# A change to a kernel

A Trainium2 kernel in Tile for eight cores. Each change is traced through the code before it is run; then its result is given, and at the end why.

## The inputs

From the reference program:

~~~python
D_MODEL = 2048
BATCH = 1
SEQ = 256
DEPTH = 1
HEAD_DIM = 128
A_HEADS = 12
DILATED_PATTERNS = ((128, 1), (512, 4), (2048, 16))
B_HEADS = 8
M_HEADS = 4
M_HEAD_DIM = 256
MEM_LEN = 256
A_WIDTH = A_HEADS * HEAD_DIM
B_WIDTH = B_HEADS * HEAD_DIM
M_WIDTH = M_HEADS * M_HEAD_DIM
N_BRANCH = 3
BLK = 128
REL_BUCKETS = 32
REL_MAX_DIST = 2048
EPS = 1e-6
IN_WIDTHS = (A_WIDTH, A_WIDTH, A_WIDTH, A_WIDTH,
             B_WIDTH, B_WIDTH, B_WIDTH, B_WIDTH, B_HEADS,
             M_WIDTH, M_WIDTH, N_BRANCH * D_MODEL)
IN_COLS = 4 * A_WIDTH + 4 * B_WIDTH + B_HEADS + 2 * M_WIDTH + N_BRANCH * D_MODEL
kernel_name = "hybrid_gated_dilated_fox_memory_block"
_drawn_inputs = setup_float32
def setup_float32(seed: int = 0) -> dict:
    key = jax.random.key(0)
    ks = jax.random.split(key, 20)
    f32 = jnp.float32
    def gain(k, shape):
        return 1.0 + 0.02 * jax.random.normal(k, shape, f32)
    return {
        "x": jax.random.normal(ks[0], (BATCH, SEQ, D_MODEL), f32),
        "mem": jax.random.normal(ks[1], (BATCH, MEM_LEN, D_MODEL), f32),
        "norm_g": gain(ks[2], (DEPTH, D_MODEL)),
        "mem_norm_g": gain(ks[3], (DEPTH, D_MODEL)),
        "w_in": jax.random.normal(ks[4], (DEPTH, D_MODEL, IN_COLS), f32) * D_MODEL ** -0.5,
        "b_forget": jnp.linspace(2.0, 6.0, B_HEADS, dtype=f32)[None]
                    + 0.1 * jax.random.normal(ks[5], (DEPTH, B_HEADS), f32),
        "b_gate": 0.02 * jax.random.normal(ks[6], (DEPTH, N_BRANCH, D_MODEL), f32),
        "rel_bias": 0.1 * jax.random.normal(ks[7], (REL_BUCKETS, A_HEADS), f32),
        "q_norm_a": gain(ks[8], (DEPTH, HEAD_DIM)),
        "k_norm_a": gain(ks[9], (DEPTH, HEAD_DIM)),
        "q_norm_b": gain(ks[10], (DEPTH, HEAD_DIM)),
        "k_norm_b": gain(ks[11], (DEPTH, HEAD_DIM)),
        "q_norm_m": gain(ks[12], (DEPTH, M_HEAD_DIM)),
        "k_norm_m": gain(ks[13], (DEPTH, M_HEAD_DIM)),
        "w_mem_kv": jax.random.normal(ks[14], (DEPTH, D_MODEL, 2 * M_WIDTH), f32) * D_MODEL ** -0.5,
        "w_proj_a": jax.random.normal(ks[15], (DEPTH, A_WIDTH, D_MODEL), f32) * A_WIDTH ** -0.5,
        "w_proj_b": jax.random.normal(ks[16], (DEPTH, B_WIDTH, D_MODEL), f32) * B_WIDTH ** -0.5,
        "w_proj_m": jax.random.normal(ks[17], (DEPTH, M_WIDTH, D_MODEL), f32) * M_WIDTH ** -0.5,
        "w_out": jax.random.normal(ks[18], (DEPTH, D_MODEL, D_MODEL), f32) * D_MODEL ** -0.5,
    }
def setup_float32(seed=0):
    import zlib
    import numpy as np
    out = dict(_drawn_inputs(seed))
    spreads = {}
    factors = {'norm_g': 8.0,
     'mem_norm_g': 8.0,
     'b_gate': 8.0,
     'rel_bias': 8.0,
     'q_norm_a': 8.0,
     'k_norm_a': 8.0,
     'q_norm_b': 8.0,
     'k_norm_b': 8.0,
     'q_norm_m': 8.0,
     'k_norm_m': 8.0}
    for name, (base, spread) in spreads.items():
        noise = np.random.default_rng([zlib.crc32(name.encode()), seed]).standard_normal(out[name].shape)
        drawn = base * np.exp(spread * noise) if base else spread * noise
        out[name] = __import__('jax').numpy.asarray(drawn.astype(out[name].dtype))
    for name, factor in factors.items():
        out[name] = (out[name] * factor).astype(out[name].dtype)
    return out
def setup_inputs():
    return {k: jnp.asarray(v).astype(jnp.bfloat16) for k, v in setup_float32(0).items()}
~~~

## The kernel

This version passes the check below. Parts that the changes do not touch are left out, as marked.

~~~python
import math
import numpy as np
import ml_dtypes
from concourse import bass, mybir
from concourse.masks import make_identity
from concourse.replica_groups import get_cc_xor_peer_info
BF = mybir.dt.bfloat16
HF = mybir.dt.float16
F32 = mybir.dt.float32
ALU = mybir.AluOpType
ACTF = mybir.ActivationFunctionType
AX = mybir.AxisListType
GROUPS = [list(range(8))]
NEG = -1.0e30
MASK = -60000.0
EPS = 1e-6
KT = 16
def input_shard_spec():
    return {}
def _bias_basis():
    d = 255 - np.arange(512)
    dc = np.maximum(d, 1).astype(np.float32)
    large = 16 + (np.log(dc / np.float32(16)) / np.float32(math.log(128)) * 16).astype(np.int32)
    bucket = np.where(d < 16, np.maximum(d, 0), np.minimum(large, 31))
    m = ((d >= 0) & (d <= 128)).astype(int) + ((d >= 0) & (d % 4 == 0)) + ((d >= 0) & (d % 16 == 0))
    out = np.zeros((34, 512), np.float32)
    for y in range(512):
        if m[y] > 0:
            out[bucket[y], y] = 1.0
    ln = np.where(m > 0, np.log(np.maximum(m, 1)), NEG).astype(np.float32)
    hi = ln.astype(ml_dtypes.bfloat16).astype(np.float32)
    out[32] = hi
    out[33] = np.where(m > 0, ln - hi, 0.0)
    return out.astype(ml_dtypes.bfloat16)
def kernel(tc, ins, outs):
    nc = tc.nc
# ... lines 37 to 39 left out
    p = pid // 2
    x, mem = ins["x"][0], ins["mem"][0]
    w_in, w_kv = ins["w_in"][0], ins["w_mem_kv"][0]
    def inline(name, arr):
        return nc.inline_tensor(arr.view(np.uint8), name=name).bitcast(BF)
    oh_d = inline("c_oh", _bias_basis())
    scr_f = nc.dram_tensor("scr_f", [3, 384], HF)
    scr_r = nc.dram_tensor("scr_r", [256], F32)
    from contextlib import ExitStack
    PE, ACT, DVE, POOL, SP = (
        mybir.EngineType.PE,
        mybir.EngineType.Activation,
        mybir.EngineType.DVE,
        mybir.EngineType.Pool,
        mybir.EngineType.SP,
    )
    with ExitStack() as es:
        pool = es.enter_context(tc.sbuf_pool(name="sbuf", bufs=1))
        acc = es.enter_context(tc.psum_pool(name="acc", bufs=4))
        tpp = es.enter_context(tc.psum_pool(name="tpp", bufs=2))
        att = es.enter_context(tc.psum_pool(name="att", bufs=2))
        es.enter_context(tc.manual_schedule(engines={PE, ACT, DVE, POOL, SP}))
        gp = nc.gpsimd
        def new_acc():
            return acc.tile([128, 512], F32, name="acc", tag="acc")
        def new_acc_h():
            return acc.tile([128, 1024], HF, name="acch", tag="acc")
        def new_att_h():
            return att.tile([128, 1024], BF, name="atth", tag="att")
        def new_tp(dt):
            return tpp.tile([128, 512 if dt == F32 else 1024], dt, name="tp", tag="tp")
        def new_att():
            return att.tile([128, 512], F32, name="att", tag="att")
        wv = w_in.rearrange("(kt p) c -> p kt c", p=128)
        kvv = w_kv.rearrange("(kt p) c -> p kt c", p=128)
        xv = x.rearrange("(t p) c -> p t c", p=128)
        xs = pool.tile([128, 2, 2048], BF, name="xs")
        ms = pool.tile([32, 2048], BF, name="ms")
        msn = pool.tile([32, 2048], HF, name="msn")
        tri = pool.tile([128, 5, 128], BF, name="tri")
        flip = pool.tile([128, 128], BF, name="flip")
        xres = pool.tile([128, 2, 256], BF, name="xres")
        RING = 14
        PACE = 4
        FREE = 12
        SLOT = 2304
        flight = []
        st = dict(next=0, issued=0, used=0)
        def paced(inst):
            if len(flight) >= FREE + PACE:
                tc.add_manual_dep(
# ... lines 91 to 95 left out
            if st.get("after"):
                tc.add_manual_dep(
                    inst.ins,
                    st["after"].ins.name,
                    mybir.DependencyInfo(mybir.DependencyClass.Sync, mybir.DependencyReason.DATA),
                    reason="the broadcast goes first",
                )
            flight.append(inst)
        chunks = []
        loaded = {}
        def ring(nk, n, parts, late=0):
            chunks.append((nk, n, parts, late))
        def plain(f):
            chunks.append(f)
        def load_x(c, eng=nc.sync):
            paced(eng.dma_start(out=xs[:, :, c * 512 : (c + 1) * 512], in_=xv[:, :, c * 512 : (c + 1) * 512]))
# ... lines 112 to 129 left out
        AK = ((0, 6), (6, 11), (11, 16))
# ... lines 131 to 135 left out
        GORD = (1, 0, 2)
        for b in GORD:
            for h in range(2):
# ... lines 139 to 142 left out
                )
        def wcols(name, k0, k1):
            return lambda: ins[name][0].rearrange("(kt p) c -> p kt c", p=128)[:, k0:k1, bass.ds(pid * 256, 256)]
        ring(8, 256, [(0, 256, wcols("w_proj_b", 0, 8))])
# ... lines 147 to 160 left out
        held = []
        def want():
            st["used"] += 1
            prefetch()
            return loaded[st["used"] - 1]
        def prefetch():
            while st["next"] < len(chunks) and (st["issued"] < max(st["used"], 1) - 1 + RING or callable(chunks[st["next"]])):
                ch = chunks[st["next"]]
                st["next"] += 1
                if callable(ch):
                    ch()
                    continue
                nk, n, parts, late = ch
                tile = pool.tile([128, SLOT], BF, name="W", tag="W", bufs=RING)
                v = tile[:, 0 : nk * n].rearrange("p (k n) -> p k n", k=nk)
                cuts = (0, nk) if len(parts) > 1 else (0, nk // 2, nk)
                for i, (o, w, f) in enumerate(parts):
                    def load(o=o, w=w, f=f, v=v, cuts=cuts):
                        for k0, k1 in zip(cuts, cuts[1:]):
                            paced(nc.sync.dma_start(out=v[:, k0:k1, o : o + w], in_=f()[:, k0:k1, :]))
                    if i < len(parts) - late:
                        load()
                    else:
                        held.append(load)
                loaded[st["issued"]] = v
                st["issued"] += 1
        ident = pool.tile([128, 128], BF, name="ident")
        make_identity(nc, ident[:])
        sm = pool.tile([46, 128], BF, name="sm")
# ... lines 190 to 192 left out
        tab = pool.tile([34, 12], BF, name="tab")
        gp.memset(tab[:], 1.0)
        gp.dma_start(out=tab[0:32, :], in_=ins["rel_bias"][:, :])
        oh = pool.tile([34, 384], BF, name="oh")
        gp.dma_start(out=oh[:], in_=oh_d[:, bass.ds(128 - r * 128, 384)])
        bfb = pool.tile([128, 8], BF, name="bfb")
        gp.dma_start(out=bfb[:], in_=ins["b_forget"][0].partition_broadcast(128))
        gp.dma_start(out=sm[32:33, :], in_=ins["q_norm_a"][:, :])
        gp.dma_start(out=sm[33:34, :], in_=ins["k_norm_a"][:, :])
        gp.dma_start(out=sm[34:35, :], in_=ins["q_norm_b"][:, :])
        gp.dma_start(out=sm[35:36, :], in_=ins["k_norm_b"][:, :])
        gp.dma_start(out=sm[36:38, :], in_=ins["q_norm_m"][0].rearrange("(a b) -> a b", b=128))
        gp.dma_start(out=sm[38:40, :], in_=ins["k_norm_m"][0].rearrange("(a b) -> a b", b=128))
        gp.dma_start(out=sm[16:32, :], in_=ins["mem_norm_g"][0].rearrange("(a b) -> a b", b=128))
        for b in range(3):
            gp.dma_start(
                out=sm[40 + 2 * b : 42 + 2 * b, :],
                in_=ins["b_gate"][0, b, bass.ds(pid * 256, 256)].rearrange("(j c) -> j c", c=128),
            )
        eF = pool.tile([128, 2, 2, 8, 128], BF, name="eF")
        gp.memset(eF[:, :, :, 1:, :], 0.0)
        for blk, val in ((0, 1.0), (1, 1.0), (2, 0.0), (3, 0.0), (4, NEG)):
            gp.memset(tri[:, blk, :], val)
        for blk, sign, val in ((0, -1, 0.0), (3, 1, NEG)):
            gp.affine_select(
                out=tri[:, blk, :],
                in_=tri[:, blk, :],
                compare_op=ALU.is_ge,
                fill=val,
                base=0,
                pattern=[[-sign, 128]],
                channel_multiplier=sign,
            )
        gp.memset(flip[:], 0.0)
        gp.affine_select(
            out=flip[:],
            in_=flip[:],
            compare_op=ALU.not_equal,
            fill=1.0,
            base=-127,
            pattern=[[1, 128]],
            channel_multiplier=1,
        )
        SC = 32.0
        eps_x = pool.tile([128, 1], F32, name="eps_x")
        nc.vector.memset(eps_x[:], EPS / SC / SC)
        eps_h = pool.tile([128, 1], F32, name="eps_h")
        nc.vector.memset(eps_h[:], EPS)
        warm = pool.tile([128, 512], BF, name="warm")
        nc.vector.memset(warm[:], 0.0)
        def rsqrt(name, ss, n, mul, eps):
            y = pool.tile([128, n], F32, name=f"rq_{name}")
            nc.scalar.activation(y[:], ss, ACTF.Ln, scale=mul, bias=eps[:])
            nc.scalar.activation(y[:], y[:], ACTF.Exp, scale=-0.5)
            return y
        wps = new_att()
        for _ in range(4):
            nc.tensor.matmul(wps[:], warm[:, 0:128], warm[:], start=True, stop=True)
        cols = pool.tile([128, 46], F32, name="cols")
        identh = pool.tile([128, 128], HF, name="identh")
        nc.vector.tensor_copy(identh[:], ident[:])
        junk = pool.tile([128, 2048], BF, name="junk")
        xT = pool.tile([128, KT, 256], HF, name="xT")
        mT = pool.tile([128, 256, KT], HF, name="mT")
        mT1 = pool.tile([128, 32, KT], HF, name="mT1")
        def transposed(k0, n):
            ps = new_tp(BF)
            if k0 == 0:
                small = new_att_h()
                nc.tensor.transpose(small[:, 0:16], sm[0:16, :], ident[0:16, 0:16])
                nc.vector.tensor_scalar(cols[:, 0:16], small[:, 0:16], 1.0 / SC, None, ALU.mult)
            v = ps[:].rearrange("p (k t) -> p k t", k=4)
            for kk in range(n):
                for t in range(2):
                    nc.tensor.transpose(
                        v[:, kk, t * 128 : t * 128 + 128],
                        xs[:, t, (k0 + kk) * 128 : (k0 + kk) * 128 + 128],
                        ident[:],
                    )
            w = 1 if k0 == 0 else 2
            for kk in range(0, n, w):
                k = k0 + kk
                g = cols[:, k : k + w].unsqueeze(2).to_broadcast([128, w, 256])
                nc.vector.tensor_tensor(xT[:, k : k + w, :], v[:, kk : kk + w], g, ALU.mult)
        G = {
            "a": pool.tile([128, 7, 384], HF, name="G_a"),
            "b": pool.tile([128, 7, 256], HF, name="G_b"),
            "m": pool.tile([128, 7, 256], HF, name="G_m"),
        }
        slotF = [0, 6]
        slotS = [1, 2]
        def evac(eng, dst, src, rs):
            if eng == "v":
                nc.vector.tensor_scalar(dst, src, rs, None, ALU.mult)
            else:
                nc.scalar.activation(dst, src, ACTF.Copy, scale=rs)
        def slot(nm, s):
            return G[nm][:, s, :]
        def exchange(nm):
            g = G[nm]
            with tc.collective(
                replica_groups=GROUPS, shared_outs=[g[:, 3:6, :]], sems=1, alternate_barrier_sems=True
            ) as cc:
                (recv,) = cc.sems
                for arm in tc.SwitchCoreId([mybir.EngineType.Pool], n=128):
                    peer = get_cc_xor_peer_info(arm.logical, 1, node_id_4=arm.node_id_4)
                    rr = arm.logical % 2
                    m = peer.peer_dma_mask
                    kw = dict(remote_sem=recv, pid=peer.peer_pid, routing_id=peer.peer_routing_id, dma_engine_mask=m)
                    cc.remote_dma(g[:, 3, :], g[:, 6 - 6 * rr, :], **kw)
                    cc.remote_dma(g[:, 4:6, :], g[:, 1:3, :], **kw)
                    cc.wait_inc(recv, 2 * m.bit_count(), acquire=[g[:, 3:6, :]])
        def broadcast(dst, src):
            with tc.collective(replica_groups=GROUPS, shared_outs=[dst], sems=1) as cc:
                inc = cc.remote_dma_broadcast_einops(dst, src, remote_sem=cc.sems[0], repeat="R p f -> S p R f")
                cc.wait_inc(cc.sems[0], inc, acquire=[dst])
        frow = pool.tile([3, 384], HF, name="frow")
        T_A = pool.tile([128, 3, 256], HF, name="T_A")
        def bias_a():
            psf = new_att()
            tabm = pool.tile([34, 3], BF, name="tabm")
            nc.vector.tensor_copy(tabm[:], tab[:, bass.ds(p * 3, 3)])
            nc.tensor.matmul(psf[0:3, 0:384], tabm[:], oh[:], start=True, stop=True)
            nc.vector.tensor_scalar(frow[:], psf[0:3, 0:384], MASK, None, ALU.max)
        aB = [new_acc() for _ in range(2)]
        ssx = pool.tile([128, 2, 4], F32, name="ssx")
        def x_chunk(c):
            if c == 0:
                transposed(0, 2)
                transposed(2, 2)
            else:
                transposed(4 * c, 4)
            for t in range(2):
                nc.scalar.activation(
                    junk[:, 0:512], xs[:, t, c * 512 : c * 512 + 512], ACTF.Square, accum_out=ssx[:, t, c : c + 1]
                )
        def b_cols(W, c, n0, n1):
            for kk in range(4):
                for t in range(2):
                    nc.tensor.matmul(
                        aB[t][:, n0:n1],
                        xT[:, c * 4 + kk, t * 128 : t * 128 + 128],
                        W[:, kk, n0:n1],
                        start=c == 0 and kk == 0 and n0 == 0,
                        stop=c == 3 and kk == 3,
                    )
        ssm = pool.tile([32, 1], F32, name="ssm")
        rsm = pool.tile([32, 1], F32, name="rsm")
        def mem_stats():
            nc.scalar.activation(junk[0:32, :], ms[:], ACTF.Square, accum_out=ssm[:])
            nc.scalar.activation(rsm[:], ssm[:], ACTF.Ln, scale=1.0 / 2048, bias=eps_h[0:32, :])
            nc.scalar.activation(rsm[:], rsm[:], ACTF.Exp, scale=-0.5)
        def mem_transpose():
            ps = new_tp(HF)
            for kt in range(KT):
                nc.tensor.transpose(
                    ps[:, kt * 32 : kt * 32 + 32], msn[:, kt * 128 : kt * 128 + 128], identh[0:32, 0:32]
                )
            nc.vector.tensor_tensor(
                mT1[:].rearrange("p t k -> p k t"),
                ps[:, 0:512].rearrange("p (k t) -> p k t", k=KT),
                cols[:, 16:32].unsqueeze(2).to_broadcast([128, KT, 32]),
                ALU.mult,
            )
        prefetch()
        x_chunk(0)
        W = want()
        b_cols(W, 0, 0, 256)
        x_chunk(1)
        b_cols(W, 0, 256, 512)
        x_chunk(2)
        W = want()
        b_cols(W, 1, 0, 256)
        b_cols(W, 1, 256, 512)
        x_chunk(3)
        W = want()
        b_cols(W, 2, 0, 256)
        b_cols(W, 2, 256, 512)
        ssx2 = pool.tile([128, 2], F32, name="ssx2")
        nc.vector.tensor_reduce(ssx2[:], ssx[:], AX.X, ALU.add)
        rs_x = rsqrt("x", ssx2[:], 2, 1.0 / 2048 / SC / SC, eps_x)
        mem_stats()
        bias_a()
        b_cols(want(), 3, 0, 512)
        for t in range(2):
            evac("v", slot("b", slotF[t]), aB[t][:, 0:256], rs_x[:, t : t + 1])
            evac("s", slot("b", slotS[t]), aB[t][:, 256:512], rs_x[:, t : t + 1])
        nc.vector.tensor_scalar(msn[:], ms[:], rsm[:], None, ALU.mult)
        exchange("b")
        gp.dma_start(out=scr_f[:, :], in_=frow[:])
        gp.dma_start(out=scr_r[:].rearrange("(t p) -> p t", p=128), in_=rs_x[:])
        def small_vectors():
            pst = new_tp(BF)
            nc.tensor.transpose(pst[:, 0:46], sm[:, :], ident[0:46, 0:46])
            nc.vector.tensor_scalar(cols[:, 16:32], pst[:, 16:32], 1.0 / SC, None, ALU.mult)
            nc.vector.tensor_copy(cols[:, 32:46], pst[:, 32:46])
            for i, (a, b, s) in enumerate(((32, 33, 128), (34, 35, 128), (36, 38, 256), (37, 39, 256))):
                nc.vector.scalar_tensor_tensor(
                    gqk[:, i : i + 1], cols[:, a : a + 1], 1.0 / math.sqrt(s), cols[:, b : b + 1], ALU.mult, ALU.mult
                )
            nc.vector.tensor_scalar(bgh[:], cols[:, 40:46], 0.5, None, ALU.mult)
        gqk = pool.tile([128, 4], F32, name="gqk")
        bgh = pool.tile([128, 6], F32, name="bgh")
        rbc = pool.tile([128, 256], F32, name="rbc")
        lfe = pool.tile([128, 8, 16], HF, name="lfe")
        T_B = pool.tile([128, 2, 256], F32, name="T_B")
        def bias_b():
            lfm = pool.tile([128, 2, 2], HF, name="lfm")
            lfe0 = lfe[:, 0, :].rearrange("p (t h) -> p t h", t=2)
            nc.vector.tensor_copy(lfm[:], lfe0[:, :, bass.ds(p * 2, 2)])
            mk = tri[:].rearrange("p b c -> p (b c)")[:, bass.ds(384 - r * 128, 256)]
            psc = new_att()
            for i in range(2):
                for t in range(2):
                    nc.tensor.matmul(
                        psc[:, i * 256 + t * 128 : i * 256 + 256],
                        lfm[:, t, i : i + 1].to_broadcast([128, 128]),
                        tri[:, 0 : 2 - t, :],
                        start=t == 0,
                        stop=t == 1,
                    )
            nc.vector.tensor_tensor(
                T_B[:],
                mk.unsqueeze(1).to_broadcast([128, 2, 256]),
                psc[:].rearrange("p (h k) -> p h k", h=2),
                ALU.subtract,
            )
        everyO = {
            "a": pool.tile([128, 8, 3, 128], BF, name="eO_a"),
            "b": pool.tile([128, 8, 2, 128], BF, name="eO_b"),
            "m": pool.tile([128, 8, 2, 128], BF, name="eO_m"),
        }
        sent = {}
        coll = {}
        def send(dst, src, i):
            return coll["cc"].remote_dma_broadcast_einops(
                dst, src, remote_sem=coll["cc"].sems[i], repeat="R p f -> S p R f"
            )
        def attention(nm):
# ... lines 432 to 437 left out
            sq = pool.tile([128, 3 * n], HF, name="sq", tag="sq")
# ... lines 439 to 441 left out
            ss = pool.tile([128, 3 * nh], F32, name=f"ssh_{nm}")
# ... lines 443 to 450 left out
            V = pool.tile([128, 2, n], HF, name=f"V_{nm}")
# ... lines 452 to 455 left out
            kn = pool.tile([128, 3, n], HF, name=f"kn_{nm}")
# ... lines 457 to 462 left out
            qT = pool.tile([128, nch, 128], HF, name=f"qT_{nm}")
            kT = pool.tile([128, nch, 256], HF, name=f"kT_{nm}")
# ... lines 465 to 486 left out
            th = pool.tile([128, n], F32, name="th", tag="th", bufs=2)
# ... lines 488 to 492 left out
            P = pool.tile([128, nh * 256], HF, name=f"P_{nm}")
            den = pool.tile([128, nh], F32, name=f"den_{nm}")
            mx = pool.tile([128, nh], F32, name=f"mx_{nm}")
            srcs = []
            for h0 in range(0, nh, 2):
                hs = list(range(h0, min(h0 + 2, nh)))
                m = len(hs)
                S = new_att()
# ... lines 501 to 515 left out
                if nm == "b":
                    src = pool.tile([128, 512], F32, name="sb")
# ... lines 518 to 536 left out
            PT = pool.tile([128, nh * 256], HF, name=f"PT_{nm}")
# ... lines 538 to 542 left out
            rd = pool.tile([128, nh], F32, name=f"rd_{nm}")
            nc.vector.reciprocal(rd[:], den[:])
            sz = pool.tile([128, n], F32, name=f"sz_{nm}")
            nc.vector.tensor_tensor(sz[:], th[:], gz, ALU.mult)
            yield
            O = new_att()
            for h in range(nh):
                for t in range(2):
                    nc.tensor.matmul(
                        O[:, h * dh : h * dh + dh],
                        PT[:, h * 256 + t * 128 : h * 256 + t * 128 + 128],
                        V[:, t, h * dh : h * dh + dh],
                        start=t == 0,
                        stop=t == 1,
                    )
            og = pool.tile([128, n], BF, name=f"og_{nm}")
            for h in range(nh):
                sl = slice(h * dh, h * dh + dh)
                nc.vector.scalar_tensor_tensor(og[:, sl], O[:, sl], rd[:, h : h + 1], sz[:, sl], ALU.mult, ALU.mult)
            yield
            ps = new_tp(BF)
            for c in range(nch):
                nc.tensor.transpose(ps[:, c * 128 : c * 128 + 128], og[:, c * 128 : c * 128 + 128], ident[:])
            oT = pool.tile([128, n], BF, name=f"oT_{nm}")
            done = nc.vector.tensor_copy(oT[:], ps[:, 0:n])
            if nm == "m":
                st["after"] = done
                for load in held:
                    load()
            dst = everyO[nm][:].rearrange("p r c q -> p r (c q)")
            if nm == "b":
                broadcast(dst, oT[:])
            else:
                sent[nm] = send(dst, oT[:], "am".index(nm))
            yield
        def proj_a(s):
            aA = [new_acc() for _ in range(2)]
            for k0, k1 in AK:
                W = want()
                for kt in range(k0, k1):
                    for t in range(2):
                        nc.tensor.matmul(
                            aA[t][:, 0:384],
                            xT[:, kt, t * 128 : t * 128 + 128],
                            W[:, kt - k0, :],
                            start=kt == 0,
                            stop=kt == KT - 1,
                        )
                    if kt % 2 and kt != KT - 1:
                        yield
            for t in range(2):
                evac("vs"[t], slot("a", (slotF, slotS)[s][t]), aA[t][:, 0:384], rs_x[:, t : t + 1])
            yield
        def proj_kv():
            aK = [new_acc() for _ in range(2)]
            for h in range(2):
                W = want()
                for kk in range(8):
                    kt = h * 8 + kk
                    for t in range(2):
                        nc.tensor.matmul(
                            aK[t][:, 0:256],
                            mT[:, t * 128 : t * 128 + 128, kt],
                            W[:, kk, :],
                            start=kt == 0,
                            stop=kt == KT - 1,
                        )
                    if kk == 3:
                        yield
                if h == 0:
                    yield
            for t in range(2):
                evac("s", slot("m", slotS[t]), aK[t][:, 0:256], SC)
            exchange("m")
            yield
        gth = pool.tile([128, 3, 2, 256], BF, name="gth")
        gss = {}
        def gates():
            for b in GORD:
                pg = new_acc()
                for h in range(2):
                    W = want()
# ... lines 625 to 637 left out
                gs = pool.tile([128, 2, 256], F32, name=f"gs{b}")
                gss[b] = gs
                nc.vector.tensor_tensor(
                    gs[:],
                    pg[:].rearrange("p (j t) -> p j t", j=2),
                    rbc[:].unsqueeze(1).to_broadcast([128, 2, 256]),
                    ALU.mult,
                )
                yield
        def gate_tanh(b):
            for jj in range(2):
                nc.scalar.activation(
                    gth[:, b, jj, :], gss[b][:, jj, :], ACTF.Tanh, scale=0.5, bias=bgh[:, 2 * b + jj : 2 * b + jj + 1]
                )
        aM = [new_acc() for _ in range(2)]
        for h in range(2):
            W = want()
            for kk in range(8):
                kt = h * 8 + kk
                for t in range(2):
                    nc.tensor.matmul(
                        aM[t][:, 0:264],
                        xT[:, kt, t * 128 : t * 128 + 128],
                        W[:, kk, :],
                        start=kt == 0,
                        stop=kt == KT - 1,
                    )
            if h == 0:
                small_vectors()
                mem_transpose()
        at = {nm: attention(nm) for nm in "bam"}
        next(at["b"])
        next(at["b"])
        ff = pool.tile([128, 2, 8], F32, name="ff")
        for t in range(2):
            nc.vector.scalar_tensor_tensor(
                ff[:, t, :], aM[t][:, 0:8], rs_x[:, t : t + 1], bfb[:], ALU.mult, ALU.add
            )
        fa = pool.tile([128, 2, 8], F32, name="fa")
        nc.vector.scalar_tensor_tensor(fa[:], ff[:], -1.0, ff[:], ALU.mult, ALU.max)
        next(at["b"])
        nc.scalar.activation(fa[:], fa[:], ACTF.Exp, scale=-1.0)
        nc.scalar.activation(fa[:], fa[:], ACTF.Ln, bias=1.0)
        for t in range(2):
            evac("s", slot("m", slotF[t]), aM[t][:, 8:264], rs_x[:, t : t + 1])
        lfb = pool.tile([128, 2, 8], HF, name="lfb")
        nc.vector.scalar_tensor_tensor(lfb[:], ff[:], 0.0, fa[:], ALU.min, ALU.subtract)
        dmT = mT[:].rearrange("p (r t) k -> p r (t k)", r=8)
        with tc.collective(replica_groups=GROUPS, shared_outs=[lfe[:], dmT], sems=2) as cc:
            inc = [
                cc.remote_dma_broadcast_einops(d, v, remote_sem=cc.sems[i], repeat="R p f -> S p R f")
                for i, (d, v) in enumerate(
                    ((lfe[:], lfb[:].rearrange("p t h -> p (t h)")), (dmT, mT1[:].rearrange("p t k -> p (t k)")))
                )
            ]
            for i, d in enumerate((lfe[:], dmT)):
                cc.wait_inc(cc.sems[i], inc[i], acquire=[d])
        gp.dma_start(out=rbc[:], in_=scr_r[:].partition_broadcast(128))
        gp.dma_start(out=T_A[:], in_=bass.AP(scr_f, 0, [[1, 128], [384, 3], [1, 256]]))
        def step(g):
            next(g, None)
        for u in range(2):
            gp.tensor_copy(xres[:, :, u * 128 : u * 128 + 128], xs[:, :, bass.ds(pid * 128 + u * 1024, 128)])
        fa0, fa1 = proj_a(0), proj_a(1)
        kv = proj_kv()
        gt = gates()
        def play(score):
            for o in score.split():
                if o in "bam":
                    step(at[o])
                elif o[0] == "t":
                    gate_tanh(int(o[1]))
                else:
                    {"0": lambda: step(fa0), "1": lambda: step(fa1), "k": lambda: step(kv), "g": lambda: step(gt),
                     "B": bias_b, "X": lambda: exchange("a")}[o]()
        play("0 0 b b 0 0 0 B b b 0 0 0 1 b 1 b 1 b 1 1 1 1 1 X")
        play("k k a k k a g a g g g m a a g m a m a g g m a m g m a m g")
        with tc.collective(
            replica_groups=GROUPS, shared_outs=[everyO["a"][:], everyO["m"][:]], sems=2
        ) as coll["cc"]:
            play("m a g m g m g")
            for i, nm in enumerate("am"):
                coll["cc"].wait_inc(coll["cc"].sems[i], sent[nm], acquire=[everyO[nm][:]])
        W_p = {"b": [want()], "a": [want(), want()], "m": [want()]}
        W_o = [want(), want()]
        eM0 = pool.tile([128, 8, 256], BF, name="eM0")
        eM1 = [pool.tile([128, 8, 128], BF, name=f"eM1{jj}") for jj in range(2)]
        mgT = pool.tile([128, 2, 2, 128], BF, name="mgT")
        def project(nm, t, jj, pu, o):
            nch = 3 if nm == "a" else 2
            for k in range(4 * nch):
                w = W_p[nm][k // 6] if nm == "a" else W_p[nm][0]
                nc.tensor.matmul(
                    pu[:, o : o + 128],
                    w[:, k % 6 if nm == "a" else k, jj * 128 : jj * 128 + 128],
                    everyO[nm][:, 2 * (k // nch) + t, k % nch, :],
                    start=k == 0,
                    stop=k == 4 * nch - 1,
                )
        part = pool.tile([128, 2, 2, 128], F32, name="part")
        def gated(nm, t, j0, j1, pu):
            d = pool.tile([128, j1 - j0, 128], F32, name=f"mp_{nm}{t}{j0}")
            nc.vector.scalar_tensor_tensor(
                d[:],
                gth[:, "abm".index(nm), j0:j1, t * 128 : t * 128 + 128],
                1.0,
                pu[:, 0 : (j1 - j0) * 128].rearrange("p (j q) -> p j q", q=128),
                ALU.add,
                ALU.mult,
            )
            return d
        def branch_b(t):
            pu = new_acc()
            for jj in range(2):
                project("b", t, jj, pu, jj * 128)
            nc.vector.scalar_tensor_tensor(
                part[:, :, t],
                gth[:, 1, :, t * 128 : t * 128 + 128],
                1.0,
                pu[:, 0:256].rearrange("p (j q) -> p j q", j=2),
                ALU.add,
                ALU.mult,
            )
        def branch_a(t):
            pu = new_acc()
            for jj in range(2):
                project("a", t, jj, pu, jj * 128)
            d = gated("a", t, 0, 2, pu)
            nc.vector.tensor_tensor(part[:, :, t], part[:, :, t], d[:], ALU.add)
        def branch_m(t, j0, j1):
            pu = new_acc() if t == 0 else new_tp(F32)
            for jj in range(j0, j1):
                project("m", t, jj, pu, (jj - j0) * 128)
            d = gated("m", t, j0, j1, pu)
            nc.vector.tensor_tensor(mgT[:, t, j0:j1], part[:, j0:j1, t], d[:], ALU.add)
# ... lines 773 to 777 left out
        PIECES = ((0, 0), (0, 1), (1, 0), (1, 1))
        fin = pool.tile([128, 2, 256], BF, name="fin")
# ... lines 780 to 843 left out
~~~

## The check

Each version is built for the chip and then run in the instruction-level simulator with its race detector on. The run must end, and the outputs must be finite and agree with the reference within bounds. A version can fail by a data race, a semaphore race, a deadlock, NaN or inf, wrong values, a read of memory that it has not written, or a refusal by the build. The simulator fills memory that was never written with NaN and refuses most reads of bytes that still belong to an earlier tile. Tile gives a tile its slot at its first write; tiles of one tag take their slots in the order in which the code first writes them, while other ready work may be reordered; a deadlock over slots is found when the kernel is built. The race detector takes semaphore waits and drains, with what follows from them, as order. Queue order serves between TensorE's matmuls and transposes, except in the row-tile case below; on another engine it does not order a compute instruction's write after an earlier compute instruction's read, whatever the distance. It also counts as data races, when nothing orders them, two engines on one PSUM bank and 32-partition quadrant, reads included; two matmuls from different row tiles of one tiling mode into one bank and quadrant; and two Pool instructions in which different Q7 cores both read or both write the same 16 partitions, the cores being counted from each operand's start partition. A wait on an engine's compute instruction covers its earlier compute instructions. Most reads of SBUF or PSUM bytes last written under another tensor's name are refused, padding included.

## Change 1, to the kernel above

~~~diff
--- before.py
+++ after.py
@@ -43,8 +43,8 @@
     def inline(name, arr):
         return nc.inline_tensor(arr.view(np.uint8), name=name).bitcast(BF)
     oh_d = inline("c_oh", _bias_basis())
+    scr_t = nc.dram_tensor("scr_t", [128, 768], HF)
     scr_f = nc.dram_tensor("scr_f", [3, 384], HF)
-    scr_r = nc.dram_tensor("scr_r", [256], F32)
     from contextlib import ExitStack
     PE, ACT, DVE, POOL, SP = (
         mybir.EngineType.PE,
@@ -77,7 +77,6 @@
         ms = pool.tile([32, 2048], BF, name="ms")
         msn = pool.tile([32, 2048], HF, name="msn")
         tri = pool.tile([128, 5, 128], BF, name="tri")
-        flip = pool.tile([128, 128], BF, name="flip")
         xres = pool.tile([128, 2, 256], BF, name="xres")
         RING = 14
         PACE = 4
@@ -223,16 +222,6 @@
                 pattern=[[-sign, 128]],
                 channel_multiplier=sign,
             )
-        gp.memset(flip[:], 0.0)
-        gp.affine_select(
-            out=flip[:],
-            in_=flip[:],
-            compare_op=ALU.not_equal,
-            fill=1.0,
-            base=-127,
-            pattern=[[1, 128]],
-            channel_multiplier=1,
-        )
         SC = 32.0
         eps_x = pool.tile([128, 1], F32, name="eps_x")
         nc.vector.memset(eps_x[:], EPS / SC / SC)
@@ -251,6 +240,8 @@
         cols = pool.tile([128, 46], F32, name="cols")
         identh = pool.tile([128, 128], HF, name="identh")
         nc.vector.tensor_copy(identh[:], ident[:])
+        ones = pool.tile([128, 1], HF, name="ones")
+        nc.vector.memset(ones[:], 1.0)
         junk = pool.tile([128, 2048], BF, name="junk")
         xT = pool.tile([128, KT, 256], HF, name="xT")
         mT = pool.tile([128, 256, KT], HF, name="mT")
@@ -314,7 +305,7 @@
             nc.vector.tensor_copy(tabm[:], tab[:, bass.ds(p * 3, 3)])
             nc.tensor.matmul(psf[0:3, 0:384], tabm[:], oh[:], start=True, stop=True)
             nc.vector.tensor_scalar(frow[:], psf[0:3, 0:384], MASK, None, ALU.max)
-        aB = [new_acc() for _ in range(2)]
+        aBF, aBS = new_acc(), new_acc()
         ssx = pool.tile([128, 2, 4], F32, name="ssx")
         def x_chunk(c):
             if c == 0:
@@ -326,16 +317,49 @@
                 nc.scalar.activation(
                     junk[:, 0:512], xs[:, t, c * 512 : c * 512 + 512], ACTF.Square, accum_out=ssx[:, t, c : c + 1]
                 )
-        def b_cols(W, c, n0, n1):
+        def b_first(W, c):
+            for kk in range(4):
+                for jj in range(2):
+                    nc.tensor.matmul(
+                        aBF[:, jj * 256 : jj * 256 + 256],
+                        W[:, kk, jj * 128 : jj * 128 + 128],
+                        xT[:, c * 4 + kk, :],
+                        start=c == 0 and kk == 0 and jj == 0,
+                        stop=c == 3 and kk == 3 and jj == 1,
+                    )
+        def b_second(W, c):
             for kk in range(4):
                 for t in range(2):
                     nc.tensor.matmul(
-                        aB[t][:, n0:n1],
+                        aBS[:, t * 256 : t * 256 + 256],
                         xT[:, c * 4 + kk, t * 128 : t * 128 + 128],
-                        W[:, kk, n0:n1],
-                        start=c == 0 and kk == 0 and n0 == 0,
-                        stop=c == 3 and kk == 3,
-                    )
+                        W[:, kk, 256:512],
+                        start=c == 0 and kk == 0 and t == 0,
+                        stop=c == 3 and kk == 3 and t == 1,
+                    )
+        rbc = pool.tile([128, 256], F32, name="rbc")
+        def rows_of_rs():
+            rs16 = pool.tile([128, 2], HF, name="rs16")
+            nc.vector.tensor_copy(rs16[:], rs_x[:])
+            ps = new_att()
+            for t in range(2):
+                nc.tensor.matmul(
+                    ps[:, t * 128 : t * 128 + 128],
+                    rs16[:, t : t + 1].to_broadcast([128, 128]),
+                    identh[:],
+                    start=t == 0,
+                    stop=t == 1,
+                )
+            nc.vector.tensor_copy(rbc[:], ps[:, 0:256])
+        def evac_T(nm, t, c0, src):
+            m = src.shape[1]
+            tk = slice(t * 128, t * 128 + 128)
+            nc.vector.tensor_tensor(
+                G[nm][:, slotF[t], c0 * 128 : (c0 + m) * 128].rearrange("p (c q) -> p c q", q=128),
+                src[:, :, tk],
+                rbc[:, tk].unsqueeze(1).to_broadcast([128, m, 128]),
+                ALU.mult,
+            )
         ssm = pool.tile([32, 1], F32, name="ssm")
         rsm = pool.tile([32, 1], F32, name="rsm")
         def mem_stats():
@@ -357,30 +381,32 @@
         prefetch()
         x_chunk(0)
         W = want()
-        b_cols(W, 0, 0, 256)
+        b_first(W, 0)
         x_chunk(1)
-        b_cols(W, 0, 256, 512)
+        b_second(W, 0)
         x_chunk(2)
         W = want()
-        b_cols(W, 1, 0, 256)
-        b_cols(W, 1, 256, 512)
+        b_first(W, 1)
+        b_second(W, 1)
         x_chunk(3)
         W = want()
-        b_cols(W, 2, 0, 256)
-        b_cols(W, 2, 256, 512)
+        b_first(W, 2)
+        b_second(W, 2)
         ssx2 = pool.tile([128, 2], F32, name="ssx2")
         nc.vector.tensor_reduce(ssx2[:], ssx[:], AX.X, ALU.add)
         rs_x = rsqrt("x", ssx2[:], 2, 1.0 / 2048 / SC / SC, eps_x)
         mem_stats()
         bias_a()
-        b_cols(want(), 3, 0, 512)
+        W = want()
+        b_first(W, 3)
+        rows_of_rs()
+        b_second(W, 3)
         for t in range(2):
-            evac("v", slot("b", slotF[t]), aB[t][:, 0:256], rs_x[:, t : t + 1])
-            evac("s", slot("b", slotS[t]), aB[t][:, 256:512], rs_x[:, t : t + 1])
+            evac_T("b", t, 0, aBF[:].rearrange("p (c t) -> p c t", c=2))
+            evac("s", slot("b", slotS[t]), aBS[:, t * 256 : t * 256 + 256], rs_x[:, t : t + 1])
         nc.vector.tensor_scalar(msn[:], ms[:], rsm[:], None, ALU.mult)
         exchange("b")
         gp.dma_start(out=scr_f[:, :], in_=frow[:])
-        gp.dma_start(out=scr_r[:].rearrange("(t p) -> p t", p=128), in_=rs_x[:])
         def small_vectors():
             pst = new_tp(BF)
             nc.tensor.transpose(pst[:, 0:46], sm[:, :], ident[0:46, 0:46])
@@ -393,7 +419,6 @@
             nc.vector.tensor_scalar(bgh[:], cols[:, 40:46], 0.5, None, ALU.mult)
         gqk = pool.tile([128, 4], F32, name="gqk")
         bgh = pool.tile([128, 6], F32, name="bgh")
-        rbc = pool.tile([128, 256], F32, name="rbc")
         lfe = pool.tile([128, 8, 16], HF, name="lfe")
         T_B = pool.tile([128, 2, 256], F32, name="T_B")
         def bias_b():
@@ -575,23 +600,147 @@
             else:
                 sent[nm] = send(dst, oT[:], "am".index(nm))
             yield
+        def attention_t(nm):
+            g = G[nm]
+            nh = 3 if nm == "a" else 2
+            n = nh * 128
+            gi = "ab".index(nm)
+            gq = g[:, bass.ds(r * 3, 1), :].squeeze(1)
+            gk = g[:, bass.ds(r * 3 + 1, 2), :].rearrange("p s n -> p (s n)")
+            gz = g[:, bass.ds(r * 3 + 3, 1), :].squeeze(1)
+            sqs = 1.0 / 64
+            sq = pool.tile([128, 3 * n], HF, name="sq", tag="sq")
+            nc.scalar.activation(sq[:, 0:n], gq, ACTF.Square, scale=sqs)
+            ssk = pool.tile([128, 2 * nh], F32, name=f"ssk_{nm}")
+            for i in range(2 * nh):
+                sl = slice(i * 128, i * 128 + 128)
+                o = sq[:, n + i * 128 : n + i * 128 + 128]
+                if i < nh // 2:
+                    nc.scalar.activation(o, gk[:, sl], ACTF.Square, scale=sqs, accum_out=ssk[:, i : i + 1])
+                else:
+                    nc.vector.tensor_tensor_reduce(
+                        o, gk[:, sl], gk[:, sl], sqs * sqs, 0.0, ALU.mult, ALU.add, ssk[:, i : i + 1]
+                    )
+            V = pool.tile([128, 2, n], HF, name=f"V_{nm}")
+            qT = pool.tile([128, n], HF, name=f"qT_{nm}")
+            yield
+            rsk = rsqrt(f"k{nm}", ssk[:], 2 * nh, 1.0 / 128 / sqs / sqs, eps_h)
+            ssq = new_tp(F32)
+            for h in range(nh):
+                nc.tensor.matmul(ssq[:, h : h + 1], sq[:, h * 128 : h * 128 + 128], ones[:], start=h == 0, stop=h == nh - 1)
+            yield
+            kn = pool.tile([128, 2, n], HF, name=f"kn_{nm}")
+            knf = kn[:].rearrange("p s n -> p (s n)")
+            for i in range(2 * nh):
+                sl = slice(i * 128, i * 128 + 128)
+                nc.vector.tensor_scalar(knf[:, sl], gk[:, sl], rsk[:, i : i + 1], None, ALU.mult)
+            rsq = rsqrt(f"q{nm}", ssq[:, 0:nh], nh, 1.0 / 128 / sqs / sqs, eps_h)
+            yield
+            nc.vector.tensor_scalar(qT[:], gq, gqk[:, gi : gi + 1], None, ALU.mult)
+            kT = pool.tile([128, nh, 256], HF, name=f"kT_{nm}")
+            ps = new_tp(HF)
+            for c in range(nh):
+                for t in range(2):
+                    nc.tensor.transpose(
+                        ps[:, c * 256 + t * 128 : c * 256 + t * 128 + 128],
+                        kn[:, t, c * 128 : c * 128 + 128],
+                        identh[:],
+                    )
+            nc.scalar.copy(kT[:].rearrange("p c q -> p (c q)"), ps[:, 0 : 2 * n])
+            nc.vector.tensor_copy(V[:], g[:, bass.ds(4 - r * 3, 2), :])
+            yield
+            th = pool.tile([128, n], F32, name="th", tag="th", bufs=2)
+            nc.vector.tensor_scalar(th[:], gz, -80.0, None, ALU.max)
+            nc.scalar.activation(th[:], th[:], ACTF.Exp, scale=-1.0)
+            nc.scalar.activation(th[:], th[:], ACTF.Ln, bias=1.0)
+            nc.scalar.activation(th[:], th[:], ACTF.Exp, scale=-1.0)
+            yield
+            P = pool.tile([128, n * 2], HF, name=f"P_{nm}")
+            den = pool.tile([128, nh], F32, name=f"den_{nm}")
+            mx = pool.tile([128, nh], F32, name=f"mx_{nm}")
+            L = pool.tile([128, nh, 256], F32, name=f"L_{nm}")
+            T = T_A if nm == "a" else T_B
+            for h0 in range(0, nh, 2):
+                h1 = min(h0 + 2, nh)
+                S = new_att()
+                for h in range(h0, h1):
+                    o = (h - h0) * 256
+                    nc.tensor.matmul(S[:, o : o + 256], qT[:, h * 128 : h * 128 + 128], kT[:, h, :], start=True, stop=True)
+                    nc.vector.scalar_tensor_tensor(
+                        L[:, h, :], S[:, o : o + 256], rsq[:, h : h + 1], T[:, h, :], ALU.mult, ALU.add
+                    )
+                nc.vector.tensor_reduce(mx[:, h0:h1], L[:, h0:h1, :], AX.X, ALU.max, negate=True)
+            yield
+            rd = pool.tile([128, nh], F32, name=f"rd_{nm}")
+            for h in range(nh):
+                sl = slice(h * 256, h * 256 + 256)
+                nc.scalar.activation(
+                    P[:, sl], L[:, h, :], ACTF.Exp, bias=mx[:, h : h + 1], accum_out=den[:, h : h + 1]
+                )
+                nc.vector.reciprocal(rd[:, h : h + 1], den[:, h : h + 1])
+                nc.vector.tensor_scalar(P[:, sl], P[:, sl], rd[:, h : h + 1], None, ALU.mult)
+            yield
+            ps = new_tp(HF)
+            for i in range(2 * nh):
+                nc.tensor.transpose(ps[:, i * 128 : i * 128 + 128], P[:, i * 128 : i * 128 + 128], identh[:])
+            PT = pool.tile([128, nh * 256], HF, name=f"PT_{nm}")
+            nc.vector.tensor_copy(PT[:, 0:512], ps[:, 0:512])
+            if nh == 3:
+                nc.scalar.copy(PT[:, 512:], ps[:, 512 : nh * 256])
+            sz = pool.tile([128, n], F32, name=f"sz_{nm}")
+            nc.vector.tensor_tensor(sz[:], th[:], gz, ALU.mult)
+            yield
+            O = new_att()
+            for h in range(nh):
+                for t in range(2):
+                    nc.tensor.matmul(
+                        O[:, h * 128 : h * 128 + 128],
+                        V[:, t, h * 128 : h * 128 + 128],
+                        PT[:, h * 256 + t * 128 : h * 256 + t * 128 + 128],
+                        start=t == 0,
+                        stop=t == 1,
+                    )
+            oT = pool.tile([128, n], BF, name=f"oT_{nm}")
+            nc.vector.tensor_tensor(oT[:], O[:, 0:n], sz[:], ALU.mult)
+            dst = everyO[nm][:].rearrange("p r c q -> p r (c q)")
+            if nm == "b":
+                broadcast(dst, oT[:])
+            else:
+                sent[nm] = send(dst, oT[:], 0)
+            yield
         def proj_a(s):
             aA = [new_acc() for _ in range(2)]
             for k0, k1 in AK:
                 W = want()
                 for kt in range(k0, k1):
-                    for t in range(2):
-                        nc.tensor.matmul(
-                            aA[t][:, 0:384],
-                            xT[:, kt, t * 128 : t * 128 + 128],
-                            W[:, kt - k0, :],
-                            start=kt == 0,
-                            stop=kt == KT - 1,
-                        )
+                    if s == 0:
+                        for jj in range(3):
+                            nc.tensor.matmul(
+                                aA[jj // 2][:, jj % 2 * 256 : jj % 2 * 256 + 256],
+                                W[:, kt - k0, jj * 128 : jj * 128 + 128],
+                                xT[:, kt, :],
+                                start=kt == 0 and jj % 2 == 0,
+                                stop=kt == KT - 1 and jj > 0,
+                            )
+                    else:
+                        for t in range(2):
+                            nc.tensor.matmul(
+                                aA[t][:, 0:384],
+                                xT[:, kt, t * 128 : t * 128 + 128],
+                                W[:, kt - k0, :],
+                                start=kt == 0,
+                                stop=kt == KT - 1,
+                            )
                     if kt % 2 and kt != KT - 1:
                         yield
+            if s == 0:
+                for t in range(2):
+                    evac_T("a", t, 0, aA[0][:].rearrange("p (c t) -> p c t", c=2))
+                    evac_T("a", t, 2, aA[1][:, 0:256].unsqueeze(1))
+                yield
+                return
             for t in range(2):
-                evac("vs"[t], slot("a", (slotF, slotS)[s][t]), aA[t][:, 0:384], rs_x[:, t : t + 1])
+                evac("vs"[t], slot("a", slotS[t]), aA[t][:, 0:384], rs_x[:, t : t + 1])
             yield
         def proj_kv():
             aK = [new_acc() for _ in range(2)]
@@ -665,7 +814,7 @@
             if h == 0:
                 small_vectors()
                 mem_transpose()
-        at = {nm: attention(nm) for nm in "bam"}
+        at = {"b": attention_t("b"), "a": attention_t("a"), "m": attention("m")}
         next(at["b"])
         next(at["b"])
         ff = pool.tile([128, 2, 8], F32, name="ff")
@@ -692,8 +841,11 @@
             ]
             for i, d in enumerate((lfe[:], dmT)):
                 cc.wait_inc(cc.sems[i], inc[i], acquire=[d])
-        gp.dma_start(out=rbc[:], in_=scr_r[:].partition_broadcast(128))
-        gp.dma_start(out=T_A[:], in_=bass.AP(scr_f, 0, [[1, 128], [384, 3], [1, 256]]))
+        gp.dma_start(
+            out=bass.AP(scr_t, 127 * 768, [[256, 3], [-768, 128], [1, 256]]),
+            in_=bass.AP(scr_f, 0, [[384, 3], [1, 128], [1, 256]]),
+        )
+        gp.dma_start(out=T_A[:], in_=scr_t[:, :].rearrange("q (h k) -> q h k", h=3))
         def step(g):
             next(g, None)
         for u in range(2):
@@ -710,8 +862,8 @@
                 else:
                     {"0": lambda: step(fa0), "1": lambda: step(fa1), "k": lambda: step(kv), "g": lambda: step(gt),
                      "B": bias_b, "X": lambda: exchange("a")}[o]()
-        play("0 0 b b 0 0 0 B b b 0 0 0 1 b 1 b 1 b 1 1 1 1 1 X")
-        play("k k a k k a g a g g g m a a g m a m a g g m a m g m a m g")
+        play("0 0 b b 0 0 0 B b 0 0 b 0 1 b 1 b 1 1 1 1 1 X")
+        play("k k a k k a g a g g g m a a g m a m a g g m a m g m m g")
         with tc.collective(
             replica_groups=GROUPS, shared_outs=[everyO["a"][:], everyO["m"][:]], sems=2
         ) as coll["cc"]:
~~~

### Trace

1. Hunks in order.
 - DRAM: `scr_t` [128,768] HF added, `scr_r` dropped.
 - `flip` tile, its memset and its affine_select are removed.
 - `ones` [128,1] HF is added with a VectorE memset.
 - `aB` (two acc tiles) becomes `aBF`, `aBS`; `b_cols` becomes `b_first` (weights stationary, output transposed) and `b_second`.
 - `rbc` moves up and is filled by `rows_of_rs` (tag att) instead of by DMA; `evac_T` is new.
 - The call sequence of the b projection changes, and the `scr_r` store goes.
 - `attention_t` is new for "b" and "a"; `attention` stays for "m".
 - `proj_a(0)` gives transposed outputs; `proj_a(1)` keeps its loop.
 - `T_A` comes through `scr_t`.
 - Both `play` scores change.

2. `b_first`, PSUM bits. At c=0, kk=0, jj=0 `start` is true on columns 0:256 of `aBF`. The Trainium skill's PSUM page says that `first_mm` clears the bits of the whole 2 KiB bank over the written quadrants. jj=1 then finds clear bits in 256:512 and overwrites. At kk=1 both halves accumulate, and so on to c=3, kk=3. `stop` falls only on jj=1; the same page says `last_mm` has no observable effect. `b_second` has the same shape with t. The sums are right.

3. `rows_of_rs`: stationary `rs16[:, t]` broadcast to [128,128], moving `identh`, gives out[m,n] = rs[n]. t=0 clears the bank and t=1 overwrites 128:256. `identh` is written on VectorE early. `rbc` is written by `tensor_copy` before `evac_T` reads it, and `gates` later reads the same `rbc`. Rounding 32-ish values to fp16 costs about 2^-11 relative, which is small.

4. `evac_T("b", t, 0, ...)`: m=2, destination columns 0:256 of `slotF[t]`, source [128,2,128] in PSUM, `rbc` in SBUF. That is one PSUM input, which VectorE allows. For "a": c0=0, m=2 covers 0:256 and c0=2, m=1 covers 256:384 of slots 0 and 6. Every column is covered.

5. `attention_t` layouts. For r=0, `gq` is slot 0, `gk` slots 1:3, `gz` slot 3, V slots 4:6. For r=1, `gq` is slot 3, `gk` 4:6, `gz` 6, V slots 1:3. `exchange` sends slot 6 (r=0) or 0 (r=1) into 3 and slots 1:3 into 4:6, so these agree. `ssq` sums the squares over d by `ones`, one column per head, with a start only on h=0; other columns overwrite. P is normalised by `rd` before the transpose, and O is [d, q], matching `sz` in [d, q]. The product is already the transposed output.

6. T_A. The scratch write puts f[h, p+k] at row 127-p, column 256h+k. The source's largest index is 768+127+255 = 1150, below 1152. The read gives T_A[q,h,k] = f[h,127-q+k], which is what `flip` (one at p+q=127) made of the old T_A[p,h,k] = f[h,p+k]. Does the second DMA wait for the first? Both name `scr_t`, and Tile tracks accesses per tensor; how its tracker treats a step of -768 is not printed. This remains a small doubt.

7. Who else read `flip`? Its readers lie in the left-out part of `attention`, which now runs only for "m". The need for it came from `T_A`, which only "a" uses. The deciding lines are left out; nothing printed makes "m" need it.

8. Steps of `attention_t("b")`. Yields: after the squares 1, after `ssq` 2, after `rsq` 3, after kT/V 4, after th 5, after L 6, after P 7, after sz 8, after the broadcast 9. There are three explicit `next(at["b"])`; the first score has b at "b b", "b", "b", "b", "b", six. Total 9, complete. T_B is first needed in step 6, after `B`, and B comes after five b steps. That closes.

9. Steps of "a": nine needed. The second score has a eight times ("a", "a", "a", "a a", "a", "a", "a"), and the third play has one. The ninth makes `sent["a"]` inside the open collective. For "m": seven in the second score and three in the third, ten, the same number as before the change.

10. Steps of `proj_a`. With AK = (0,6),(6,11),(11,16), a yield comes after kt = 1, 3, 5, 7, 9, 11, 13: seven. The eighth `next` runs kt = 14, 15, then the evacuation, then the last yield. The new score in full: 0 0 b b 0 0 0 B b 0 0 b 0 1 b 1 b 1 1 1 1 1 X.
 - Zeros: 2+3+2+1 = 8. `fa0` finishes, and slots 0 and 6 are written.
 - Ones: one, one, then five before X: 7.
 The old score had "1 b 1 b 1 b 1 1 1 1 1", which is 3+5 = 8. Did the change cut a yield from the s=1 path? `if kt % 2 and kt != KT - 1: yield` is unchanged and common to both paths. So seven steps leave `fa1` paused after kt=13.

11. Does a later line step `fa1` again? The second score is k k a k k a g a g g g m a a g m a m a g g m a m g m m g and the third is m a g m g m g; neither holds a "1", and no other printed line calls `step(fa1)`. So `evac("vs"[t], slot("a", slotS[t]), aA[t][:, 0:384], rs_x[:, t : t + 1])` is never issued.

12. What follows. `slotS = [1, 2]`, so `G["a"][:, 1:3, :]` has no writer: `fa0` writes slots 0 and 6, and the exchange writes 3:6. X runs `cc.remote_dma(g[:, 4:6, :], g[:, 1:3, :], **kw)`, which reads 2×384 fp16 per partition that nothing ever wrote, and delivers them to the peer's slots 4:6. On r=0 the squares of `gk` then read slots 1:3 directly, and V is the peer's unwritten slots; on r=1 V is slots 1:3. `G_a` has its own name in a pool with bufs=1, so no earlier loop tile leaves plausible values there. The bytes are the simulator's NaN fill, and would run through `ssk` or V into `everyO["a"]`.

13. Does the half-finished `aA` block anything? Its three `want()` calls have all happened (the third at kt=11, in step 6), so the chunk order holds. Its acc slots have the matmul of kt=13 as last access, so as far as Tile's slots go, and no further, later `new_acc` tiles can follow it. No cycle arises from it.

14. Other first failures. Race: `rbc` and `T_A` have tracked writers, apart from the doubt in step 6. The operands of `tensor_tensor_reduce` are SBUF only, and the matmuls mix BF and HF as the earlier projection did. The certain fault, on every core and schedule, is the unwritten slots 1 and 2 of `G["a"]`, met at exchange("a"). The forecast is a read of memory never written; the same bytes would appear as NaN if the check reported only the values.

Verdict before the run: it reads memory that it has not written, or goes out of bounds (chance of passing: 3 in 100).

### Result

The version read memory that it had not written, or went out of bounds.

~~~text
concourse.bass_interp.WorkerFailure: Worker process crashed during simulation: 1 (exit code 1), 2 (exit code 1), 3 (exit code 1), 4 (exit code 1), 5 (exit code 1), 6 (exit code 1), 8 (exit code 1)
Worker 1 raised RuntimeError: Attempt to read data for sbuf tensor G_a_177 (id: 27) accessed memory that's uninitialized
(The other workers' errors are in this exception's `raised`, and on stderr.)
~~~

## Trying a fix

Steps 10 to 12 found this: `play` gives `fa1` seven steps of eight, so `evac("vs"[t], slot("a", slotS[t]), ...)` never runs. Worker 1's message names `G_a_177`, the tile holding those slots 1 and 2. The repair has to supply the eighth step before `X`.

~~~diff
--- before.py
+++ after.py
@@ -863,5 +863,5 @@
                     {"0": lambda: step(fa0), "1": lambda: step(fa1), "k": lambda: step(kv), "g": lambda: step(gt),
                      "B": bias_b, "X": lambda: exchange("a")}[o]()
-        play("0 0 b b 0 0 0 B b 0 0 b 0 1 b 1 b 1 1 1 1 1 X")
+        play("0 0 b b 0 0 0 B b 0 0 b 0 1 b 1 b 1 1 1 1 1 1 X")
         play("k k a k k a g a g g g m a a g m a m a g g m a m g m m g")
         with tc.collective(
~~~

The eighth `1` issues the matmuls of kt = 14 and 15 and both evacuations into slots 1 and 2 before `exchange("a")`; the three `want()` calls of `fa1` are already made, so chunk order and slots stay. The printed counts for `fa0`, `b`, `a`, `m` and `kv` come out complete. The remaining risk lies in what the crash hid: the values of `attention_t("a")`. That risk is moderate. Chance of passing: 80 in 100.

The patched version passed the check.

The run confirms that one more `1` before `X` lets the kernel pass; the patched version was not run on a chip. The patch cures the fault: the eighth step of `fa1` now issues both evacuations before `exchange("a")`. It gives up no part of the change and adds no order beyond that of the tile's own accesses. The pass covers the `scr_t` pair and `attention_t("a")` under this check only. For `m` the printed code gives ten tokens, as before the change, and not a complete count: some yields of `attention` are in left-out lines.

## Why change 1 failed

The deciding rule is the code's own generator count: `proj_a` evacuates only in its eighth step, and a generator that is not stepped again issues nothing more. Before the change the first score held eight `1` tokens (three single, then five), so the evacuation came before `X`. The check's refusal of unwritten bytes only reports the loss. By the code a chip would be harmed too (not run): keys and values of branch a would be whatever SBUF held.

The trace in hindsight. The forecast was right. Steps 10 to 12 decided it, and they hold. The nine steps of "b" and of "a" and the ten of "m" also hold. The patched version keeps the `scr_t` pair of step 6 unchanged, so its doubt about the -768 step is settled for the check, not for a chip. Step 7 rested on left-out lines for the readers of `flip`; the pass shows that the kernel builds and runs without that tile.

To carry over. When a change rewrites a hand-written score that steps generators, or moves their yields, count for each generator the yields against the tokens, and check that the step holding its last write comes before the token that sends or reads the buffer.
